# A change to a kernel

A Trainium2 kernel in Tile. Each change is traced through the code before it is run; then its result is given, and at the end why.

## The inputs

From the reference program:

~~~python
D_MODEL = 1024
BATCH = 1
SEQ = 1024
DEPTH = 2
N_MIXERS = 2
N_ATT_LAYERS = (DEPTH + 1) // N_MIXERS
N_HGRN_LAYERS = DEPTH // N_MIXERS
HEAD_DIM = 64
N_Q_HEADS = D_MODEL // HEAD_DIM
N_KV_HEADS = N_Q_HEADS // 4
GROUP = N_Q_HEADS // N_KV_HEADS
Q_DIM = N_Q_HEADS * HEAD_DIM
KV_DIM = N_KV_HEADS * HEAD_DIM
WINDOW = 128
ATT_BLOCK = 128
ROPE_DIM = HEAD_DIM // 4
ROPE_THETA = 500000.0
HGRN_EXPAND = 128
HGRN_HEADS = D_MODEL // HGRN_EXPAND
HGRN_KEY = HGRN_EXPAND
HGRN_VAL = D_MODEL // HGRN_HEADS
HGRN_KW = HGRN_HEADS * HGRN_KEY
HGRN_VW = HGRN_HEADS * HGRN_VAL
HGRN_IN_DIM = 3 * HGRN_KW + 2 * HGRN_VW
HGRN_CHUNK = 64
D_FF = -(-8 * D_MODEL // (3 * 256)) * 256
PLE_DIM = 256
ALPHA = (2 * DEPTH) ** 0.25
BETA = (8 * DEPTH) ** -0.25
LN_EPS = 1e-5
kernel_name = 'hybrid_swa_hgrn2_deepnorm_encoder'
_drawn_inputs = setup_inputs
def setup_inputs(seed: int = 0) -> dict:
    key = jax.random.key(seed)
    ks = jax.random.split(key, 17)
    f32 = jnp.float32
    D = D_MODEL
    def nrm(k, shape, scale):
        return jax.random.normal(k, shape, f32) * scale
    return {
        'x': nrm(ks[0], (BATCH, SEQ, D), 1.0),
        'p': nrm(ks[1], (DEPTH, BATCH, SEQ, PLE_DIM), 1.0),
        'att_w_qkv': nrm(ks[2], (N_ATT_LAYERS, D, Q_DIM + 2 * KV_DIM), D ** -0.5),
        'att_sink': nrm(ks[3], (N_ATT_LAYERS, N_Q_HEADS), 0.5),
        'att_w_o': nrm(ks[4], (N_ATT_LAYERS, Q_DIM, D), BETA * Q_DIM ** -0.5),
        'hgrn_w_in': nrm(ks[5], (N_HGRN_LAYERS, D, HGRN_IN_DIM), D ** -0.5),
        'hgrn_lb_logits': nrm(ks[6], (DEPTH, 2, HGRN_KW), 0.1),
        'hgrn_norm_g': 1.0 + nrm(ks[7], (N_HGRN_LAYERS, HGRN_VAL), 0.01),
        'hgrn_w_o': nrm(ks[8], (N_HGRN_LAYERS, HGRN_VW, D), BETA * HGRN_VW ** -0.5),
        'ln_mix_g': 1.0 + nrm(ks[9], (DEPTH, D), 0.01),
        'ln_mix_b': nrm(ks[10], (DEPTH, D), 0.01),
        'ffn_w_in': nrm(ks[11], (DEPTH, D, 2 * D_FF), D ** -0.5),
        'ffn_w_out': nrm(ks[12], (DEPTH, D_FF, D), BETA * D_FF ** -0.5),
        'ln_ffn_g': 1.0 + nrm(ks[13], (DEPTH, D), 0.01),
        'ln_ffn_b': nrm(ks[14], (DEPTH, D), 0.01),
        'ple_w_gate': nrm(ks[15], (DEPTH, D, D), D ** -0.5),
        'ple_w_proj': nrm(ks[16], (DEPTH, PLE_DIM, D), BETA * PLE_DIM ** -0.5),
    }
def setup_inputs(seed=0):
    import zlib
    import numpy as np
    out = dict(_drawn_inputs(seed))
    spreads = {}
    factors = {'att_sink': 8.0,
     'hgrn_lb_logits': 8.0,
     'hgrn_norm_g': 8.0,
     'ln_mix_g': 3.869,
     'ln_mix_b': 3.806,
     'ln_ffn_g': 3.998,
     'ln_ffn_b': 3.699}
    for name, (base, spread) in spreads.items():
        noise = np.random.default_rng([zlib.crc32(name.encode()), seed]).standard_normal(out[name].shape)
        drawn = base * np.exp(spread * noise) if base else spread * noise
        out[name] = jnp.asarray(drawn.astype(out[name].dtype))
    for name, factor in factors.items():
        out[name] = (out[name] * factor).astype(out[name].dtype)
    return out
~~~

## The kernel

This version passes the check below. Parts that the changes do not touch are left out, as marked.

~~~python
import math
import numpy as np
import concourse.bass as bass
from concourse import mybir
F32 = mybir.dt.float32
F32R = mybir.dt.float32r
U8 = mybir.dt.uint8
AF = mybir.ActivationFunctionType
ALU = mybir.AluOpType
PSUM = bass.MemoryType.PSUM
P = 128
S = 1024
D = 1024
KT = D // P
HALF = 512
NB = S // P
NQ, NKV, HD = 16, 4, 64
DFF = 2816
FT = DFF // P
NH = 8
ALPHA = math.sqrt(2.0)
EPS = 1e-5
FP = FT // 2
KH = KT // 2
AHEAD = 4
NA = 4
ORDER = [1, 2, 6, 7, 4, 5, 3]
def build(tc, xT, pT, wqkv, watt_o, whg, wvh, whg_o, wfi, wfo, wpg, wpp, sink, lbl, ngd, lnp,
# ... lines 29 to 31 left out
    def f32(ap):
        return ap.bitcast(F32)
    def view(tile, offset, dims):
        base = tile[:]
        return bass.AP(tensor=base.tensor, offset=offset, ap=[list(base.ap[0])] + [list(d) for d in dims])
    with (
        tc.tile_pool(name="const", bufs=1) as cp,
        tc.tile_pool(name="acts", bufs=48) as ap_,
        tc.tile_pool(name="wts", bufs=1) as wp,
        tc.tile_pool(name="tmp", bufs=1) as tp,
        tc.tile_pool(name="mmps", bufs=3, space=PSUM) as mp,
        tc.tile_pool(name="kept", bufs=1, space=bass.MemoryType.DRAM) as dp,
    ):
        idn = cp.tile([P, P], F32, name="idn")
        onef = cp.tile([P, P], F32, name="onef")
        dve.memset(onef, 1.0 / D)
        ones = cp.tile([P, P], F32R, name="ones")
        dve.tensor_copy(ones, onef)
        eps = cp.tile([P, 1], F32, name="eps")
        dve.memset(eps, EPS)
        lnt = cp.tile([P, 2, 2, 2, KT], F32, name="lnt")
        def A(name, dt=F32):
            return ap_.tile([P, HALF], dt, tag="a", name=name)
        def T(tag, name, bufs=2, dt=F32):
            return tp.tile([P, HALF], dt, tag=tag, bufs=bufs, name=name)
        def MM(name):
            return mp.tile([P, HALF], F32, tag="mm", name=name)
        def split(hi, lo, src, eng=None):
            act.copy(hi, src)
            (eng or dve).tensor_tensor(lo, src, f32(hi), op=ALU.subtract)
        def load_w(src, shape, name, eng=None):
            raw = wp.tile([P, 4 * P], F32, tag="raw", bufs=3, name=f"r_{name}")
            n = shape[0] * shape[1]
            sync.dma_start(raw[:, :n], src)
            hl = wp.tile([P, 2, 4 * P], F32R, tag="hl", bufs=5, name=f"w_{name}")
            split(hl[:, 0, :n], hl[:, 1, :n], raw[:, :n], eng)
            v = hl[:, :, :n].rearrange("p c (k m) -> p c k m", k=shape[0])
            return v[:, 0], v[:, 1]
        def chunks(nk):
            n = -(-nk // 4)
            return [(nk * i // n, nk * (i + 1) // n) for i in range(n)]
        def load_tile(w, m, nk, name, k0=0, eng=None):
            r = []
            for a, b in chunks(nk):
                e = eng[(a > 0) % len(eng)] if isinstance(eng, list) else eng
                wh, wl = load_w(w[m, :, (k0 + a) * P:(k0 + b) * P], (b - a, P), f"{name}_{m}_{a}", e)
                r += [(wh[:, i], wl[:, i]) for i in range(b - a)]
            return r
        def load_v(src, name, eng=None):
            r = []
            for a in range(0, KT, 2):
                wh, wl = load_w(src(a), (2, 2 * P), f"{name}{a}", eng)
                r += [(wh[:, i], wl[:, i]) for i in range(2)]
            return r
        def D_(tag):
            return dp.tile([P, HALF], F32, tag=tag, name=tag)
        plan, ready, at, begun = [], [], [0], [0]
        def will(key, fn, *args):
            plan.append((key, fn, args, None))
        def will2(key, begin, fn):
            plan.append((key, fn, (), begin))
        def fetch_w():
            if at[0] < len(plan):
                while begun[0] < min(at[0] + 3, len(plan)) and (begun[0] <= at[0] or plan[begun[0]][3]):
                    if plan[begun[0]][3]:
                        plan[begun[0]][3]()
                    begun[0] += 1
                key, fn, args, _ = plan[at[0]]
                ready.append((key, fn(*args)))
                at[0] += 1
        def take_w(*key, ahead=1):
            if not ready:
                fetch_w()
            k, w = ready.pop(0)
            assert k == key, (k, key)
            while len(ready) < ahead and at[0] < len(plan) and (not ready or plan[at[0]][3]):
                fetch_w()
            return w
        fx = {}
        def pair_of(raw, name, eng=None):
            hl = wp.tile([P, 2, HALF], F32R, tag="hl", bufs=5, name=name)
            split(hl[:, 0], hl[:, 1], raw, eng)
            return hl[:, 0], hl[:, 1]
        def blocks(hl):
            return [(hl[0][:, k * P:(k + 1) * P], hl[1][:, k * P:(k + 1) * P]) for k in range(4)]
        def get(src):
            raw = A("wraw")
            sync.dma_start(raw, src)
            return raw
        def sums(a, b, c, d):
            s3 = A("s3")
            pool.tensor_tensor(s3, a, c, op=ALU.subtract)
            pool.tensor_tensor(c, c, d, op=ALU.add)
            pool.tensor_tensor(a, c, a, op=ALU.subtract)
            pool.tensor_tensor(b, b, a, op=ALU.subtract)
            return s3, c, a, b
        def ffn_plan(li):
            steps = []
            def step(key, begin, fn):
                steps.append((key, begin or (lambda: None), fn))
            def w_src(f, c):
                return wfi[li][f, :, c * HALF:(c + 1) * HALF]
            def one(key, src):
                box = []
                step(key, lambda: box.append(get(src)), lambda: blocks(pair_of(box.pop(), "w1")))
            def head(f, st):
                def load():
                    st["r"] = [get(w_src(g, c)) for g in (f, FT + f) for c in range(2)]
                def first():
                    return blocks(pair_of(st["r"][0], "wp1"))
                def second():
                    r = blocks(pair_of(st["r"][1], "wp2"))
                    a11, a12, a21, a22 = st["r"]
                    st["a22"] = a22
                    st["s3"] = s3 = A("s3")
                    pool.tensor_tensor(s3, a11, a21, op=ALU.subtract)
                    tmp = A("s1")
                    pool.tensor_tensor(tmp, a21, a22, op=ALU.add)
                    st["s1"] = tmp
                    pool.tensor_tensor(a11, tmp, a11, op=ALU.subtract)
                    st["s2"] = a11
                    return r
                return load, first, second
            def mid_tail(f, st):
                def s4():
                    a12 = st["r"][1]
                    pool.tensor_tensor(a12, a12, st["s2"], op=ALU.subtract)
                    st["s4"] = a12
                    return blocks(pair_of(st["s2"], "wp6"))
                m = [(("w", f, 6), None, s4),
                     (("w", f, 5), None, lambda: blocks(pair_of(st["s1"], "wp5"))),
                     (("w", f, 7), None, lambda: blocks(pair_of(st["s3"], "wp7")))]
                t = [(("w", f, 4), None, lambda: blocks(pair_of(st["a22"], "wp4"))),
                     (("w", f, 3), None, lambda: blocks(pair_of(st["s4"], "wp3")))]
                return m, t
            for f in range(NA):
                one(("w", f, 1), w_src(f, 0))
                one(("w", f, 2), w_src(f, 1))
            tails = {}
            for f in range(FT):
                st = {}
                load, first, second = head(f, st)
                m, t = mid_tail(f, st)
                if f < NA:
                    def both(load=load, m=m, st=st):
                        load()
                        a11, a12, a21, a22 = st["r"]
                        st["a22"] = a22
                        st["s3"] = s3 = A("s3")
                        pool.tensor_tensor(s3, a11, a21, op=ALU.subtract)
                        st["s1"] = s1 = A("s1")
                        pool.tensor_tensor(s1, a21, a22, op=ALU.add)
                        pool.tensor_tensor(a11, s1, a11, op=ALU.subtract)
                        st["s2"] = a11
# ... lines 186 to 194 left out
            def out_src(p, k):
                if p == 1:
                    return wfo[li][2 * k, :, :HALF]
                if p == 2:
                    return wfo[li][2 * k + 1, :, :HALF]
                if p == 4:
                    return wfo[li][2 * k + 1, :, HALF:]
                return fx["sums"][p, k]
            for p in ORDER:
                for k in range(FP):
                    box = []
                    def begin(p=p, k=k, box=box):
                        box.append(get(out_src(p, k)))
                        box.append(get(fx["kept"][p, k]))
                    def fin(p=p, k=k, box=box):
                        w = blocks(pair_of(box[0], "wo", pool if p not in (7,) else None))
                        hl = fx["pool"].tile([P, 2, HALF], F32R, tag="x", bufs=16, name="hs")
                        split(hl[:, 0], hl[:, 1], box[1])
                        return w, (hl[:, 0], hl[:, 1])
                    step(("o", p, k), begin, fin)
            return steps
        def plan_all():
            def qkv(i):
                will(("qkv", i), load_tile, wqkv, i, KT, "qkv", 0, [dve,pool])
            def vatt():
                will(("v",), load_v, lambda a: wqkv[10 + a // 4, :, (a % 4) * 2 * P:(a % 4 + 2) * 2 * P], "v")
            for i in (8, 9):
                qkv(i)
            vatt()
            for i in range(8):
                qkv(i)
            vatt()
            for i in (8, 9, *range(8)):
                qkv(i)
            for h in range(2):
                for m in range(KT):
                    will(("ao", m), load_tile, watt_o, m, KT, "ao", 0, None if h else [dve, pool])
            def ffn(li):
                for key, begin, fn in ffn_plan(li):
                    will2(key, begin, fn)
                for h in range(2):
                    for m in range(KT):
                        will(("pp", m), load_tile, wpp[li], m, 2, "pp")
                        will(("pg", m), load_tile, wpg[li], m, KT, "pg")
            def z(i, n):
                will(("z", i, n), load_tile, whg, i * NH + n, KT, "hz", 0, pool)
            def load(n):
                if n % 2 == 0:
                    will(("hv", n // 2), load_v, lambda a: wvh[n // 2, :, a * 2 * P:(a + 2) * 2 * P], "hv", pool)
                for i in (1, 2, 0):
                    z(i, n)
            ffn(0)
            load(0)
            for n in range(NH):
                load(n)
                if n > 1:
                    z(3, n - 2)
                if n + 1 < NH:
                    load(n + 1)
                if n > 0:
                    z(3, n - 1)
                if n + 1 == NH:
                    z(3, n - 1)
            z(3, NH - 1)
            z(3, NH - 1)
            for h in range(2):
                for m in range(KT):
                    will(("ho", m), load_tile, whg_o, m, KT, "ho")
            ffn(1)
        def mm3(ps, w, x, start, stop, free=False):
            pe.matmul(ps, lhsT=w[0], rhs=x[0], start=start, stop=False, skip_group_check=free)
            pe.matmul(ps, lhsT=w[0], rhs=x[1], start=False, stop=False, skip_group_check=free)
            pe.matmul(ps, lhsT=w[1], rhs=x[0], start=False, stop=stop, skip_group_check=free)
        def chain(*gens):
            for g in gens:
                yield from g
        def lin_steps(w, xs, ps):
            for k, (wk, xk) in enumerate(zip(w, xs)):
                mm3(ps, wk, xk, k == 0, k == len(xs) - 1)
                if k % 2:
                    yield
        def lin(w, xs, name):
            ps = MM(name)
            yield from lin_steps(w, xs, ps)
            return ps
        def weave(main, side, ratio=1):
            due = 0.0
            for _ in main:
                due += ratio
                while due >= 1:
                    next(side, None)
                    due -= 1
            drain(side)
        def drain(gen):
            for _ in gen:
                pass
        def new_x(y, name):
            hi, lo = A(f"xh_{name}", F32R), A(f"xl_{name}", F32R)
            split(hi, lo, y, pool)
            return hi, lo
        def sum_in(s, y, m, yprev, eng=None):
            if m == 1:
                (eng or dve).tensor_tensor(s, yprev, y, op=ALU.add)
            elif m > 1:
                (dve if m == KT - 1 else eng or dve).tensor_tensor(s, s, y, op=ALU.add)
        def average(ps, one, src):
            hi, lo = T("t0", "avh", dt=F32R), T("t1", "avl", dt=F32R)
            split(hi, lo, src)
            pe.matmul(ps, lhsT=one, rhs=hi, start=True, stop=False)
            pe.matmul(ps, lhsT=one, rhs=lo, start=False, stop=True)
        def combine(Y, k):
            a, b, c, d = Y[k][0], Y[k][1], Y[k + KH][0], Y[k + KH][1]
            def keep(t, eng):
                hl = fx["pool"].tile([P, 2, HALF], F32R, tag="x", bufs=16, name="xc")
                split(hl[:, 0], hl[:, 1], t, eng)
                return hl[:, 0], hl[:, 1]
# ... lines 311 to 316 left out
            fx["x"][5].append(keep(t1, dve))
            fx["x"][7].append(keep(t3, dve))
            yield
            fx["x"][4].append(keep(t4, pool))
            hi, lo = A("xh22", F32R), A("xl22", F32R)
            split(hi, lo, d, dve)
            fx["x"][3].append((hi, lo))
            for m in (k, k + KH):
                for h in range(2):
                    sync.dma_start(fx["y"][m, h], Y[m][h])
            yield
        def layer_norm(ys, s, li, which, X, h, Y=None, bank=None):
            yield
            yield
            mu = (bank or MM)("mu")
            average(mu, ones, s)
            v = T("to", "v")
            for m in range(KT):
                dve.tensor_tensor(ys[m], ys[m], mu, op=ALU.subtract)
                if m == 0:
                    act.activation(v, ys[m], AF.Square)
                else:
                    sq = T("t0", "sq")
                    act.activation(sq, ys[m], AF.Square)
                    (pool if m % 2 else dve).tensor_tensor(v, v, sq, op=ALU.add)
                yield
            yield
            yield
            var = (bank or MM)("var")
            average(var, ones, v)
            rs = T("t1", "rs")
            act.activation(rs, var, AF.Sqrt, bias=eps[:, 0:1])
            for part in (rs[:, :HALF // 2], rs[:, HALF // 2:]):
                dve.reciprocal(part, part)
                yield
            mixed = which == 0 and h == 1
            for m in [m + i for m in range(KH) for i in (0, KH)] if mixed else range(KT):
                dve.tensor_tensor(ys[m], ys[m], rs, op=ALU.mult)
                act.activation(ys[m], ys[m], AF.Identity, bias=lnt[:, li, which, 1, m:m + 1],
                               scale=lnt[:, li, which, 0, m:m + 1])
                if not mixed:
                    X[m][h] = new_x(ys[m], f"{li}{which}{m}{h}")
                elif m >= KH:
                    yield from combine(Y, m - KH)
                yield
        def attention(X, Y):
            with (
                tc.tile_pool(name="qp", bufs=1) as qp,
                tc.tile_pool(name="aps", bufs=1, space=PSUM) as aps,
            ):
                am = qp.tile([P, 3 * P], F32, bufs=1, name="am")
                snk = qp.tile([P, 4, 4], F32, name="snk")
                rt = {}
                def rope_tab(h):
                    rt[h] = [T("to", f"rt{i}{h}") for i in range(2)]
                    for i in range(2):
                        sync.dma_start(rt[h][i], rope[h, :, i])
                perm = [(i + 8) % 16 if i < 16 else i for i in range(32)]
                def rotate(ps, h, hi, lo):
                    sw = T("t0", "sw")
                    dve.stream_shuffle(sw, ps, perm)
                    pool.tensor_tensor(sw, sw, rt[h][1], op=ALU.mult)
                    a = T("t1", "ra")
                    dve.tensor_tensor(a, ps, rt[h][0], op=ALU.mult)
                    dve.tensor_tensor(a, a, sw, op=ALU.add)
                    split(hi, lo, a, pool)
                Kt = [[None, None], [None, None]]
                Km = [None, None]
                V = [None] * NB
                Q = [[None, None], [None, None]]
                def xs(h):
                    return [X[k][h] for k in range(KT)]
                def k_proj(h):
                    for j in range(2):
                        ps = yield from lin(take_w("qkv", 8 + j), xs(h), "kps")
                        Kt[j][h] = (A(f"kh{j}{h}", F32R), A(f"kl{j}{h}", F32R))
                        rotate(ps, h, *Kt[j][h])
                def k_mid():
                    for j in range(2):
                        Km[j] = (A(f"kmh{j}", F32R), A(f"kml{j}", F32R))
                        for i in range(2):
                            pool.tensor_copy(Km[j][i][:, :2 * P], f32(Kt[j][0][i][:, 2 * P:]))
                            pool.tensor_copy(Km[j][i][:, 2 * P:], f32(Kt[j][1][i][:, :2 * P]))
                def q_proj(j, h):
                    Q[j][h] = (qp.tile([P, 4, HALF], F32R, tag="q", bufs=8, name=f"qh{j}{h}"),
                               qp.tile([P, 4, HALF], F32R, tag="q", bufs=8, name=f"ql{j}{h}"))
                    for t in range(4):
                        ps = yield from lin(take_w("qkv", 4 * j + t), xs(h), "qps")
                        rotate(ps, h, Q[j][h][0][:, t], Q[j][h][1][:, t])
# ... lines 406 to 423 left out
                def scores(b, j):
# ... lines 425 to 433 left out
                    mx = tp.tile([P, 2, 4], F32, tag="mx", bufs=3, name="mx")
                    early = j == 0 and b < 3
                    if early:
                        pq = [qp.tile([P, 4, HALF], F32, tag="q", bufs=8, name=f"pq{r}") for r in range(2)]
# ... lines 438 to 440 left out
                    for t in range(4):
                        yield
                        sp = [aps.tile([P, 3 * P], F32, tag="s", bufs=2, name=f"s{i}") for i in range(2)]
# ... lines 444 to 454 left out
                    ng = tp.tile([P, 2, 4], F32, tag="ng", bufs=2, name="ng")
                    dve.tensor_scalar_mul(ng, mx, -1.0)
                    es = tp.tile([P, 2, 4], F32, tag="es", bufs=2, name="es")
                    dve.tensor_tensor(es, sk, mx, op=ALU.subtract)
                    act.activation(es, es, AF.Exp)
                    den = tp.tile([P, 2, 4], F32, tag="den", bufs=2, name="den")
# ... lines 461 to 471 left out
                def values(b, j, kbs, ss):
# ... lines 473 to 476 left out
                    def add_in(r, i, kb, ph, pl):
                        vt = V[kb][:, 2 * j + r].rearrange("p c d -> p (c d)")
                        pe.matmul(op, lhsT=vt, rhs=ph, start=i == 0, stop=False)
                        pe.matmul(op, lhsT=vt, rhs=pl, start=False, stop=i == n - 1)
                        if i == n - 1:
                            d_, s_ = (slice(0, 64), slice(64, 128)) if r == 0 else (slice(64, 128), slice(0, 64))
                            act.copy(of[d_], op[s_])
                            dve.tensor_tensor(of[d_], of[d_], op[d_], op=ALU.add)
                    for r in range(2):
                        for i, kb in enumerate(kbs):
                            yield
                            tps = aps.tile([P, HALF], F32, tag="pt", bufs=2, name="tps")
# ... lines 489 to 492 left out
                            if i == 0:
                                op = aps.tile([P, HALF], F32, tag="o", bufs=1, name="o")
# ... lines 495 to 511 left out
                def both(a, b):
                    live = [a, b]
                    while live:
                        for g in list(live):
                            if next(g, 0) == 0:
                                live.remove(g)
                        yield
                seen = set()
                def groups(gs):
                    prev = None
                    for g in gs:
                        box = []
                        def first(g=g, box=box):
                            box.append((yield from scores(*g)))
                        if prev is None:
# ... lines 527 to 572 left out
        def ffn_ple(li, X, Y, pend):
            with (
                tc.tile_pool(name="hp", bufs=16) as hp,
                tc.tile_pool(name="fps", bufs=5, space=PSUM) as fps,
            ):
                fx["pool"] = hp
                fx["y"] = {(m, h): D_(f"y{m}{h}") for m in range(KT) for h in range(2)}
                fx["kept"] = {(p, k): D_(f"h{p}_{k}") for p in ORDER for k in range(FP)}
                fx["sums"] = {(p, k): D_(f"w{p}_{k}") for p in (3, 5, 6, 7) for k in range(FP)}
                xs = fx["x"] = {p: [] for p in (3, 4, 5, 6, 7)}
                xs[1] = [X[k][0] for k in range(KH)]
                xs[2] = [X[k + KH][0] for k in range(KH)]
                u1s, g0s = {}, {}
                lag = []
                def bank(name):
                    return fps.tile([P, HALF], F32, tag="f", name=name)
                def times(ps, f, p, start):
                    w = take_w("w", f, p, ahead=AHEAD)
                    for k in range(KH):
                        mm3(ps, w[k], xs[p][k], start and k == 0, k == KH - 1, True)
                        if k % 2:
                            yield
                def early(f):
                    x = bank("xa")
                    yield from times(x, f, 1, True)
                    u1 = u1s[f] = A("u1")
                    act.copy(u1, x)
                    z = bank("za")
                    yield from times(z, f, 2, True)
                    g0s[f] = g0 = A("g0")
                    dve.tensor_tensor(g0, u1, z, op=ALU.add)
                    act.activation(g0, g0, AF.Silu)
                def head(f, st):
                    x = st["x"] = bank("x")
                    yield from times(x, f, 1, True)
                    u1 = T("t0", "u1")
                    act.copy(u1, x)
                    z = MM("z")
                    yield from times(z, f, 2, True)
                    g0 = st["g0"] = A("g0")
                    dve.tensor_tensor(g0, u1, z, op=ALU.add)
# ... lines 614 to 618 left out
                    def out(t):
                        if u1 is None:
                            act.copy(t, x)
                        else:
                            dve.tensor_tensor(t, u1, x, op=ALU.add)
# ... lines 624 to 630 left out
                def tail(f, st):
                    x, z, u2, u3 = (st[n] for n in ("x", "z", "u2", "u3"))
                    yield from times(x, f, 4, False)
                    if f in u1s:
                        up = T("to", "up")
                        dve.tensor_tensor(up, u1s[f], x, op=ALU.add)
                        h0 = g0s[f]
                        dve.tensor_tensor(h0, h0, up, op=ALU.mult)
                    else:
                        h0 = st["g0"]
                        act.activation(h0, h0, AF.Silu)
                        dve.tensor_tensor(h0, h0, x, op=ALU.mult)
                    yield from times(z, f, 3, False)
                    h1 = A("h1")
                    dve.tensor_tensor(h1, u2, z, op=ALU.add)
                    act.activation(h1, h1, AF.Silu)
                    dve.tensor_tensor(h1, h1, u3, op=ALU.mult)
                    st["h"] = h0, h1
                def spill(k, sa, sb):
                    (a, b), (c, d) = sa["h"], sb["h"]
                    t3, t2, t4 = A("th3"), A("th2"), A("th4")
                    pool.tensor_tensor(t3, d, b, op=ALU.subtract)
                    pool.tensor_tensor(b, b, a, op=ALU.subtract)
                    pool.tensor_tensor(t2, d, b, op=ALU.subtract)
                    pool.tensor_tensor(t4, c, t2, op=ALU.subtract)
                    lag.append([(fx["kept"][p, k], t) for p, t in zip(ORDER, (a, c, t2, t3, t4, b, d))])
                def w_sums(k):
                    e, o = wfo[li][2 * k], wfo[li][2 * k + 1]
                    a, b, c, d = get(e[:, :HALF]), get(o[:, :HALF]), get(e[:, HALF:]), get(o[:, HALF:])
                    s3, s1, s2, s4 = sums(a, b, c, d)
                    lag.append([(fx["sums"][p, k], t) for p, t in ((7, s3), (5, s1), (6, s2), (3, s4))])
                def store(n=0):
                    while len(lag) > n:
                        for dst, src in lag.pop(0):
                            sync.dma_start(dst, src)
                def matmuls_in():
                    sts = {}
                    for f in range(FT):
                        st = sts[f] = {}
                        if f >= NA:
                            yield from head(f, st)
                        if f:
                            yield from tail(f - 1, sts[f - 1])
                        store()
                        yield from mid(f, st)
                        if f % 2 == 0 and f:
                            spill(f // 2 - 1, sts.pop(f - 2), sts.pop(f - 1))
                        elif f % 2:
                            w_sums(f // 2)
                    yield from tail(FT - 1, sts[FT - 1])
                    store()
                    spill(FP - 1, sts[FT - 2], sts[FT - 1])
                    store()
                def matmuls_out():
                    s = {}
                    for m in range(KT):
                        for h in range(2):
                            Y[m][h] = A(f"y{m}{h}")
                    for m0, h in ((0, 0), (0, 1), (KH, 1), (KH, 0)):
                        for m in range(m0, m0 + KH):
                            sync.dma_start(Y[m][h], fx["y"][m, h])
                    xb, zb = [], []
                    def done(p, i):
# ... lines 694 to 720 left out
                    def sum_up(h, m):
                        n = order[h].index(m)
                        if n == 0:
                            s[h] = T("to", f"s{h}")
                        sum_in(s[h], Y[m][h], n, Y[order[h][0]][h], pool)
                    for p in ORDER:
                        if p == 1:
                            xb[:] = [bank("ox") for _ in range(4)]
                        elif p in (2, 5):
                            zb[:] = [bank("oz"), *(MM("oz") for _ in range(3))]
                        into = xb if p in (1, 6, 7, 4) else zb
                        for k in range(FP):
                            w, hh = take_w("o", p, k, ahead=AHEAD - 1)
                            for i in range(4):
                                mm3(into[i], w[i], hh, p in (1, 2, 5) and k == 0, k == FP - 1, True)
                                if k == FP - 1:
                                    done(p, i)
                            yield
                            yield
                        if p == 4:
                            xb.clear()
                            norms[0] = layer_norm([Y[m][0] for m in range(KT)], s[0], li, 1, X, 0, None, bank)
                            yield "half"
                    norms[1] = layer_norm([Y[m][1] for m in range(KT)], s[1], li, 1, X, 1, None, bank)
                def ple(h):
                    pv = []
                    for k in range(2):
                        raw = T("t1", "praw")
                        sync.dma_start(raw, pT[li, k * P:(k + 1) * P, h * HALF:(h + 1) * HALF])
                        hl = hp.tile([P, 2, HALF], F32R, tag="x", name=f"p{k}{h}")
                        split(hl[:, 0], hl[:, 1], raw)
                        pv.append((hl[:, 0], hl[:, 1]))
                    xs = [X[k][h] for k in range(KT)]
                    for m in range(KT):
                        wpr = take_w("pp", m)
                        pr = fps.tile([P, HALF], F32, tag="f", name="pr")
                        for k in range(2):
                            mm3(pr, wpr[k], pv[k], k == 0, k == 1)
                        yield
                        ps = yield from lin(take_w("pg", m), xs, "pgps")
                        sg = T("t0", "psg")
                        end = li == 1 and m == KT - 1
                        w = HALF // 2 if end else HALF
                        for a in range(0, HALF, w):
                            c = slice(a, a + w)
                            act.activation(sg[:, c], ps[:, c], AF.Sigmoid)
                            dve.tensor_tensor(sg[:, c], sg[:, c], pr[:, c], op=ALU.mult)
                            (dve if end else pool).tensor_tensor(Y[m][h][:, c], Y[m][h][:, c], sg[:, c], op=ALU.add)
                            if li == 1:
                                sync.dma_start(outT[m * P:(m + 1) * P, h * HALF + a:h * HALF + a + w], Y[m][h][:, c])
                def renew(h):
                    for m in range(KT):
                        X[m][h] = new_x(Y[m][h], f"n{m}{h}")
                        yield
                norms = {}
                def all_early():
                    for f in range(NA):
                        yield from early(f)
                weave(all_early(), pend, 2)
                drain(matmuls_in())
                out = matmuls_out()
                while next(out) != "half":
                    pass
                weave(out, norms[0], 0.9)
                weave(ple(0), norms[1], 0.7)
                if li == 1:
                    drain(ple(1))
                    return None
                weave(ple(1), renew(0), 1)
                return renew(1)
        def hgrn(X, Y, pend):
            O = [[None, None] for _ in range(NH)]
            with (
                tc.tile_pool(name="gp", bufs=2) as gp,
                tc.tile_pool(name="gps", bufs=1, space=PSUM) as gps,
            ):
                hm = gp.tile([P, 8, P], U8, bufs=1, name="hm")
# ... lines 798 to 801 left out
                ng = gp.tile([P, 1], F32, bufs=1, name="ng")
                sync.dma_start(ng, ngd)
                onev = gp.tile([P, P], F32R, bufs=1, name="onev")
                dve.tensor_scalar_mul(onev, onef, float(D))
                lg = gp.tile([P, 2, 2, NH], F32, bufs=1, name="lg")
                sync.dma_start(lg, lbl)
                lm = gp.tile([P, 2, NH], F32, bufs=1, name="lm")
# ... lines 809 to 816 left out
                lb = gp.tile([P, 2, NH], F32, bufs=1, name="lb")
                dve.tensor_tensor(lb, lg[:, 0], lg[:, 1], op=ALU.add)
                dve.tensor_tensor(lb, lb, lg[:, 0], op=ALU.subtract)
                lbm = gp.tile([P, 2, NH], F32, bufs=1, name="lbm")
                dve.tensor_scalar_sub(lbm, lb, 1.0)
                om = gp.tile([P, 2, NH], F32, bufs=1, name="om")
                dve.tensor_scalar(om, lb, -1.0, 1.0, ALU.mult, ALU.add)
                st = {}
                V = {}
                def G(tag, name, bufs, shape=(2, HALF)):
                    return gp.tile([P, *shape], F32, tag=tag, bufs=bufs, name=name)
                def aux(name):
                    return gps.tile([P, HALF], F32, tag="aux", bufs=3, name=name)
                def v_proj(pr, h):
                    w = take_w("hv", pr)
                    vt = V[pr, h] = G("v", f"v{pr}{h}", 3, (4, 2 * P))
# ... lines 833 to 844 left out
                def z(i, n, h):
                    xs = [X[k][h] for k in range(KT)]
                    ps = yield from lin(take_w("z", i, n), xs, "zps")
                    sg = T("t0", "sg")
                    act.activation(sg, ps, AF.Sigmoid)
                    return ps, sg
                def gate(n, h):
                    ps, sg = yield from z(3, n, h)
                    dve.tensor_tensor(sg, sg, ps, op=ALU.mult)
                    dve.scalar_tensor_tensor(O[n][h], O[n][h], ng[:, 0:1], sg, ALU.mult, ALU.mult)
# ... lines 855 to 868 left out
                def levels(n, h):
# ... lines 870 to 872 left out
                    lv = gps.tile([P, 4, P], F32, tag="lv", bufs=2, name="lv0")
# ... lines 874 to 879 left out
                    for l in range(7):
                        B = 1 << l
                        lv = gps.tile([P, 4, P], F32, tag="lv", bufs=2, name=f"lv{l + 1}")
# ... lines 883 to 904 left out
                        if l == 6:
                            dst = t["t128"] = gp.tile([P, 2, 4], F32, tag="t128", bufs=3, name=f"tt{n}{h}")
# ... lines 907 to 912 left out
                def states(n, h):
# ... lines 914 to 917 left out
                    U = []
                    for d in range(2):
# ... lines 920 to 929 left out
                        if d == 0:
                            for c in range(4):
                                if c < 3:
                                    dst = Ss[:, 0, c + 1]
                                elif h == 0:
                                    S1 = t["Snext"] = gp.tile([P, P], F32, tag="Sn", bufs=2, name="Sn")
# ... lines 936 to 985 left out
                def load(n, h):
                    if n % 2 == 0:
                        yield from v_proj(n // 2, h)
                    yield from proj(n, h)
                def work(n, h):
                    if h == 0 and n > 0:
                        yield from out(n - 1, 0)
                    yield from levels(n, h)
                    yield from states(n, h)
                    if h == 1 and n + 1 < NH:
                        yield from out(n, 1)
                weave(load(0, 0), pend, 0.75)
                for n in range(NH):
                    def main0():
                        yield from load(n, 1)
                        if n > 1:
                            yield from gate(n - 2, 0)
                    def main1():
                        if n + 1 < NH:
                            yield from load(n + 1, 0)
                        if n > 0:
                            yield from gate(n - 1, 1)
                        if n + 1 == NH:
                            yield from gate(n - 1, 0)
# ... lines 1010 to 1014 left out
                def split_o(n, h):
                    tag = slots[h][n]
                    if tag:
                        hl = gp.tile([P, 2, HALF], F32R, tag=tag, bufs=count[tag], name=f"oh{n}{h}")
                        hi, lo = hl[:, 0], hl[:, 1]
                    else:
                        hi, lo = A(f"ohh{n}{h}", F32R), A(f"ohl{n}{h}", F32R)
                    split(hi, lo, O[n][h])
                    oh[h].append((hi, lo))
                def splits(h, a, b):
                    for n in range(a, b):
                        split_o(n, h)
                        yield
                norms = {}
                def out_proj(h):
                    s = T("to", "s")
                    ys = []
                    for m in range(KT):
                        ps = yield from lin(take_w("ho", m), oh[h], "hops")
                        y = Y[m][h] = A(f"hy{m}{h}")
                        dve.scalar_tensor_tensor(y, f32(X[m][h][0]), ALPHA, ps, ALU.mult, ALU.add)
                        dve.scalar_tensor_tensor(y, f32(X[m][h][1]), ALPHA, y, ALU.mult, ALU.add)
                        sum_in(s, y, m, ys[-1] if ys else None, pool)
                        ys.append(y)
                    norms[h] = layer_norm(ys, s, 1, 0, X, h, Y)
# ... lines 1040 to 1045 left out
        X = [[None, None] for _ in range(KT)]
        Y = [[None, None] for _ in range(KT)]
        def fetch_x(h, k):
            raw = A("xraw")
            sync.dma_start(raw, xT[k * P:(k + 1) * P, h * HALF:(h + 1) * HALF])
            return raw
        def split_x(h, k, raw):
            X[k][h] = A(f"x0h{k}{h}", F32R), A(f"x0l{k}{h}", F32R)
            split(*X[k][h], raw)
        pend = attention(X, Y)
        pend = ffn_ple(0, X, Y, pend)
        pend = hgrn(X, Y, pend)
        ffn_ple(1, X, Y, pend)
def _tiles(w):
    k, m = w.shape
    return w.reshape(k // P, P, m // P, P).transpose(2, 1, 0, 3).reshape(m // P, P, k)
def _head_order():
    return [h for j in range(2) for t in range(4) for h in (8 * j + t, 8 * j + 4 + t)]
# ... lines 1064 to 1078 left out
        pT=inp["p"][:, 0].transpose(0, 2, 1),
# ... lines 1080 to 1086 left out
        wpg=np.stack([_tiles(w) for w in inp["ple_w_gate"]]),
        wpp=np.stack([_tiles(w) for w in inp["ple_w_proj"]]),
# ... lines 1089 to 1113 left out
def kernel(**inputs):
# ... lines 1115 to 1119 left out
    for name, a in _layout({k: np.asarray(v) for k, v in inputs.items()}).items():
        arrays[f"in_{name}_dram"] = a
        args.append(nc.dram_tensor(f"in_{name}_dram", a.shape, mybir.dt.from_np(a.dtype), kind="ExternalInput").ap())
    args.append(nc.dram_tensor("out_0_dram", (D, S), F32, kind="ExternalOutput").ap())
# ... lines 1124 to 1128 left out
~~~

## The check

Each version is built for the chip and then run in the instruction-level simulator with its race detector on. The run must end, and the outputs must be finite and agree with the reference within bounds. A version can fail by a data race, a semaphore race, a deadlock, NaN or inf, wrong values, a read of memory that it has not written, or a refusal by the build. The simulator fills memory that was never written with NaN and refuses most reads of bytes that still belong to an earlier tile. Tile gives a tile its slot at its first write; tiles of one tag take their slots in the order in which the code first writes them, while other ready work may be reordered; a deadlock over slots is found when the kernel is built.

## Change 1, to the kernel above

~~~diff
--- before.py
+++ after.py
@@ -167,6 +167,18 @@
             for f in range(NA):
                 one(("w", f, 1), w_src(f, 0))
                 one(("w", f, 2), w_src(f, 1))
+                if f == 1:
+                    for m in range(KT):
+                        box = []
+                        def begin(m=m, box=box):
+                            raw = wp.tile([P, 4 * P], F32, tag="raw", bufs=3, name="r_pp")
+                            sync.dma_start(raw[:, :2 * P], wpp[li][m])
+                            box.append(raw)
+                        def fin(box=box):
+                            hl = wp.tile([P, 2, HALF], F32R, tag="hl", bufs=5, name="w_pp")
+                            split(hl[:, 0, :2 * P], hl[:, 1, :2 * P], box[0][:, :2 * P])
+                            return [tuple(hl[:, i, k * P:(k + 1) * P] for i in range(2)) for k in range(2)]
+                        step(("pp", m), begin, fin)
             tails = {}
             for f in range(FT):
                 st = {}
@@ -207,10 +219,12 @@
                         box.append(get(out_src(p, k)))
                         box.append(get(fx["kept"][p, k]))
                     def fin(p=p, k=k, box=box):
-                        w = blocks(pair_of(box[0], "wo", pool if p not in (7,) else None))
-                        hl = fx["pool"].tile([P, 2, HALF], F32R, tag="x", bufs=16, name="hs")
-                        split(hl[:, 0], hl[:, 1], box[1])
-                        return w, (hl[:, 0], hl[:, 1])
+                        r = []
+                        for raw, eng, name in ((box[0], pool, "wo"), (box[1], dve, "hs")):
+                            hl = fx["pool"].tile([P, 2, HALF], F32R, tag="x", bufs=16, name=name)
+                            split(hl[:, 0], hl[:, 1], raw, eng)
+                            r.append((hl[:, 0], hl[:, 1]))
+                        return blocks(r[0]), r[1]
                     step(("o", p, k), begin, fin)
             return steps
         def plan_all():
@@ -234,8 +248,19 @@
                     will2(key, begin, fn)
                 for h in range(2):
                     for m in range(KT):
-                        will(("pp", m), load_tile, wpp[li], m, 2, "pp")
-                        will(("pg", m), load_tile, wpg[li], m, KT, "pg")
+                        box = []
+                        def begin(m=m, box=box):
+                            raw = fx["pool"].tile([P, 2, HALF], F32, tag="x", bufs=16, name="r_pg")
+                            sync.dma_start(raw.rearrange("p c n -> p (c n)"), wpg[li][m])
+                            box.append(raw)
+                        def fin(box=box):
+                            r = []
+                            for c in range(2):
+                                hl = fx["pool"].tile([P, 2, HALF], F32R, tag="x", bufs=16, name="w_pg")
+                                split(hl[:, 0], hl[:, 1], box[0][:, c])
+                                r += blocks((hl[:, 0], hl[:, 1]))
+                            return r
+                        will2(("pg", m), begin, fin)
             def z(i, n):
                 will(("z", i, n), load_tile, whg, i * NH + n, KT, "hz", 0, pool)
             def load(n):
@@ -323,17 +348,23 @@
             fx["x"][3].append((hi, lo))
             for m in (k, k + KH):
                 for h in range(2):
-                    sync.dma_start(fx["y"][m, h], Y[m][h])
+                    act.dma_start(fx["y"][m, h], Y[m][h])
             yield
         def layer_norm(ys, s, li, which, X, h, Y=None, bank=None):
             yield
             yield
             mu = (bank or MM)("mu")
             average(mu, ones, s)
-            v = T("to", "v")
+            mixed = which == 0 and h == 1
+            v = None if mixed else T("to", "v")
+            var = (bank or MM)("var") if mixed else None
             for m in range(KT):
                 dve.tensor_tensor(ys[m], ys[m], mu, op=ALU.subtract)
-                if m == 0:
+                if mixed:
+                    sq = T("t0", "sq")
+                    act.activation(sq, ys[m], AF.Square)
+                    pe.matmul(var, lhsT=onef, rhs=sq, start=m == 0, stop=m == KT - 1)
+                elif m == 0:
                     act.activation(v, ys[m], AF.Square)
                 else:
                     sq = T("t0", "sq")
@@ -342,14 +373,14 @@
                 yield
             yield
             yield
-            var = (bank or MM)("var")
-            average(var, ones, v)
+            if not mixed:
+                var = (bank or MM)("var")
+                average(var, ones, v)
             rs = T("t1", "rs")
             act.activation(rs, var, AF.Sqrt, bias=eps[:, 0:1])
             for part in (rs[:, :HALF // 2], rs[:, HALF // 2:]):
                 dve.reciprocal(part, part)
                 yield
-            mixed = which == 0 and h == 1
             for m in [m + i for m in range(KH) for i in (0, KH)] if mixed else range(KT):
                 dve.tensor_tensor(ys[m], ys[m], rs, op=ALU.mult)
                 act.activation(ys[m], ys[m], AF.Identity, bias=lnt[:, li, which, 1, m:m + 1],
@@ -578,6 +609,7 @@
                 fx["pool"] = hp
                 fx["y"] = {(m, h): D_(f"y{m}{h}") for m in range(KT) for h in range(2)}
                 fx["kept"] = {(p, k): D_(f"h{p}_{k}") for p in ORDER for k in range(FP)}
+                fx["pr"] = {(m, h): D_(f"pr{m}{h}") for m in range(KT) for h in range(2)}
                 fx["sums"] = {(p, k): D_(f"w{p}_{k}") for p in (3, 5, 6, 7) for k in range(FP)}
                 xs = fx["x"] = {p: [] for p in (3, 4, 5, 6, 7)}
                 xs[1] = [X[k][0] for k in range(KH)]
@@ -662,7 +694,7 @@
                 def store(n=0):
                     while len(lag) > n:
                         for dst, src in lag.pop(0):
-                            sync.dma_start(dst, src)
+                            act.dma_start(dst, src)
                 def matmuls_in():
                     sts = {}
                     for f in range(FT):
@@ -679,8 +711,8 @@
                             w_sums(f // 2)
                     yield from tail(FT - 1, sts[FT - 1])
                     store()
-                    spill(FP - 1, sts[FT - 2], sts[FT - 1])
-                    store()
+                    late.append(lambda: spill(FP - 1, sts[FT - 2], sts[FT - 1]))
+                late = []
                 def matmuls_out():
                     s = {}
                     for m in range(KT):
@@ -730,7 +762,11 @@
                             zb[:] = [bank("oz"), *(MM("oz") for _ in range(3))]
                         into = xb if p in (1, 6, 7, 4) else zb
                         for k in range(FP):
-                            w, hh = take_w("o", p, k, ahead=AHEAD - 1)
+                            if p == 1 and k == 1:
+                                late.pop()()
+                            if p == 1 and k == 4:
+                                store()
+                            w, hh = take_w("o", p, k, ahead=6)
                             for i in range(4):
                                 mm3(into[i], w[i], hh, p in (1, 2, 5) and k == 0, k == FP - 1, True)
                                 if k == FP - 1:
@@ -742,22 +778,32 @@
                             norms[0] = layer_norm([Y[m][0] for m in range(KT)], s[0], li, 1, X, 0, None, bank)
                             yield "half"
                     norms[1] = layer_norm([Y[m][1] for m in range(KT)], s[1], li, 1, X, 1, None, bank)
+                def shares():
+                    pv = {}
+                    for h in range(2):
+                        for k in range(2):
+                            raw = A("praw")
+                            sync.dma_start(raw, pT[li, k * P:(k + 1) * P, h * HALF:(h + 1) * HALF])
+                            hl = hp.tile([P, 2, HALF], F32R, tag="x", bufs=16, name=f"p{k}{h}")
+                            split(hl[:, 0], hl[:, 1], raw)
+                            pv[k, h] = hl[:, 0], hl[:, 1]
+                    yield
+                    for m in range(KT):
+                        w = take_w("pp", m, ahead=3)
+                        for h in range(2):
+                            ps = bank("pr")
+                            for k in range(2):
+                                mm3(ps, w[k], pv[k, h], k == 0, k == 1)
+                            yield
+                            t = A("prs")
+                            act.copy(t, ps)
+                            act.dma_start(fx["pr"][m, h], t)
                 def ple(h):
-                    pv = []
-                    for k in range(2):
-                        raw = T("t1", "praw")
-                        sync.dma_start(raw, pT[li, k * P:(k + 1) * P, h * HALF:(h + 1) * HALF])
-                        hl = hp.tile([P, 2, HALF], F32R, tag="x", name=f"p{k}{h}")
-                        split(hl[:, 0], hl[:, 1], raw)
-                        pv.append((hl[:, 0], hl[:, 1]))
                     xs = [X[k][h] for k in range(KT)]
                     for m in range(KT):
-                        wpr = take_w("pp", m)
-                        pr = fps.tile([P, HALF], F32, tag="f", name="pr")
-                        for k in range(2):
-                            mm3(pr, wpr[k], pv[k], k == 0, k == 1)
-                        yield
-                        ps = yield from lin(take_w("pg", m), xs, "pgps")
+                        pr = T("t1", "pr")
+                        sync.dma_start(pr, fx["pr"][m, h])
+                        ps = yield from lin(take_w("pg", m, ahead=2), xs, "pgps")
                         sg = T("t0", "psg")
                         end = li == 1 and m == KT - 1
                         w = HALF // 2 if end else HALF
@@ -775,8 +821,10 @@
                 norms = {}
                 def all_early():
                     for f in range(NA):
+                        if f == 2:
+                            yield from shares()
                         yield from early(f)
-                weave(all_early(), pend, 2)
+                weave(all_early(), pend, 1)
                 drain(matmuls_in())
                 out = matmuls_out()
                 while next(out) != "half":
~~~

### Trace

1. Hunks in the diff's order.
 - `ffn_plan`: eight `("pp", m)` steps after the `f == 1` pair, using `wp` tags "raw" (3 slots) and "hl" (5).
 - `fin` of the "o" steps: both operands now take tag "x" (16 slots) in `fx["pool"]`.
 - `plan_all`: the per-half "pp" entries go; "pg" becomes `will2` with raw and split tiles in "x".
 - `combine`: the spill of Y moves to the act queue.
 - `layer_norm`: the mixed case sums squares in PSUM with `onef`; `var` is taken early from MM.
 - `fx["pr"]`: 16 new DRAM tiles.
 - `store`: act queue.
 - `matmuls_in`: the last `spill` is deferred through `late`, with its `store()`.
 - `matmuls_out`: `late` is called at p=1, k=1, `store()` at k=4, and `ahead` rises from 3 to 6.
 - `shares`/`ple`: the projection is computed early and kept in DRAM.
 - `weave(all_early(), pend, 1)`, with `shares` before `early(2)`.

2. Do the plan keys still match their takes? The plan runs (w,0,1), (w,0,2), (w,1,1), (w,1,2), pp 0 to 7, (w,2,1) and onwards. `all_early` takes `early(0)`, `early(1)`, the eight pp keys, then `early(2)`. `ple` takes only "pg", eight times for each half, and the plan holds two passes of eight. The assertion `k == key` holds.

3. Can the pp raws exhaust "raw"? `fetch_w` begins entries up to `at[0] + 2`, so three raws are open at most. The next begin comes after the `fin` of the oldest, whose split is the last reader of that slot. The DMA fills columns 0 to 255, and `box[0][:, :2 * P]` reads just those. Closed.

4. The mixed variance: `pe.matmul(var, lhsT=onef, rhs=sq, start=m == 0, stop=m == KT - 1)`. Both operands are fp32 in SBUF, the output is one [128, 512] fp32 bank, and `onef` holds 1/D. Does another group open in that bank? `mu` and `var` are separate MM tiles out of three slots, while `early` and `shares` use `bank`, which belongs to `fps`. The Trainium skill says a matmul with `first_mm` clears bits over its whole bank and quadrants; only this group lives in that bank. The sum over eight tiles times 1/D is the same quantity that `average` gave. Nothing wrong here.

5. Does "x" run short when `shares` takes four slots for `pv`? `all_early` has yielded about eight times by then, and `pend` has two opening yields, eight in the square loop, two more and two for the reciprocal halves before any `combine`. So the pv tiles are written before most `keep` tiles, and their last readers are the pp matmuls of m=7, which depend on no `keep`. Parts of `combine` are left out, so an exact count is not formed. No cycle shows.

6. `fx["pr"]`: `shares` issues `act.dma_start(fx["pr"][m, h], t)` for every m and h before `ple` reads that key. Both are in program order on one DRAM tile, so the tracked dependency orders them across the two queues.

7. Now the deferred spill. Who writes `fx["kept"][p, 10]`? FP is 11, so the last spill has k=10. `spill` issues no DMA; it ends in `lag.append([(fx["kept"][p, k], t) ...])`. The only issuer is `store`, and the printed calls after the deferral are just `if p == 1 and k == 4: store()`. The former order had `store()` before `matmuls_out` began.
 Who reads it? The begin of `("o", 1, 10)` does `box.append(get(fx["kept"][p, k]))`, where `get` issues `sync.dma_start(raw, src)` at once. Is that begin called before k=4?

8. Run `take_w` by hand, numbering the "o" entries of p=1 from 0.
 - The last `times` call takes ("w", 21, 3) with `ahead=AHEAD`, which is 4. Afterwards `ready` holds o0 to o3, and fetching o3 begins through o5. Those kept tiles were stored during `matmuls_in`.
 - k=0: o0 is popped and o1 to o3 remain. With `ahead=6`, o4, o5 and o6 are fetched. Fetching o6 has `at` at 6, so `begun[0] < at[0] + 3` begins through o8.
 - k=1: `late.pop()()` runs the spill, which fills `lag` and issues no DMA. Then o1 is popped, o7 is fetched, and o9 is begun. Is kept[1, 9] written? It came from `spill(9, ...)` at f=20 and was flushed by the loop's `store()` at f=21. Fine.
 - k=2: o2 is popped, o8 is fetched with `at` at 8, and the limit 11 begins o10. That calls `get(fx["kept"][1, 10])`.
 - k=3: o9 is fetched and o11, that is (p=2, k=0), is begun.
 - k=4: `store()` finally issues the write of kept[1, 10].
 The read comes two trips before its write in program order.

9. Could something else have flushed `lag` between k=1 and k=2? The loop body there is `take_w`, four `mm3` and two yields. `done` is called only when `k == FP - 1`, so its hidden body does not matter. The consumer `while next(out) != "half": pass` calls no `store`. Could the begin be held back? Its condition `begun[0] <= at[0] or plan[begun[0]][3]` is true, because `will2` gives every "o" entry a begin.

10. Does dependency tracking repair this? It orders accesses as the code records them. A read recorded first becomes a read with no earlier writer, and the later store becomes a write after that read. The tile h1_10 has bufs=1 and is created afresh by `D_` in each `ffn_ple`; for li=0 nothing at all has written it. The fetched tile is then split into the moving operand of o10, so the data really is consumed.

11. Remaining places. kept[p, 10] for the other p is read only at later "o" entries, begun no earlier than fetches well past o11, after the store at k=4. The `sums` tiles are flushed by the `store()` after the last `tail`. For "x", six ready entries hold twelve slots and the current one two, within 16. `pg` begins come after all "o" entries, so `fx["pool"]` is the current pool.

12. Weighing: the one fault is certain on every schedule, since it lies in trace order. The load of `kept[1, 10]` precedes the only write of that tile. In the first FFN this is a read of DRAM bytes that were never written. The forecast is a refusal as an unwritten read; NaN downstream, or a rejection while building, are the lesser alternatives for the same fault.

Verdict before the run: it reads memory that it has not written, or goes out of bounds (chance of passing: 4 in 100).

### Result

The version produced NaN or inf.

~~~text
NonfiniteError: h1_10_4390 has 65536 nan elements, 100%
~~~

## Trying a fix

Step 8 found this fault. The tile `h1_10_4390` is `kept[1, 10]`, and its 65536 NaN elements are all of 128 by 512. The `store()` at k=4 must precede the begin in `take_w` at k=2. Moving it to k=2 keeps the deferred `spill` and `ahead=6`.

~~~diff
--- before.py
+++ after.py
@@ -765,5 +765,5 @@
                             if p == 1 and k == 1:
                                 late.pop()()
-                            if p == 1 and k == 4:
+                            if p == 1 and k == 2:
                                 store()
                             w, hh = take_w("o", p, k, ahead=6)
~~~

At k=2 `store()` records the writes of all seven `kept[p, 10]` tiles before `take_w` begins o10, so its load depends on a write. The spill remains at k=1, and no tile or slot is added. The loads of `kept[1, 10]` now wait for its store, which needs none of them. The remaining risk is a second fault further on, in the `pg` loads, the `pr` tiles or left-out lines, hidden by the early stop. Chance of passing: 85 in 100.

The patched version passed the check.

The pass confirms that storing at k=2, before that trip's `take_w`, gives the load of `kept[1, 10]` its data; the patched version was not run on a chip. It cures the fault. The gap between the `spill` and its `store()` shrinks from three trips to one. No trip is left over: a deeper `ahead` would need an earlier store. No run tested the other hunks alone.

## Why change 1 failed

The deciding rule is that a load must follow its producer in program order, and the code shows where that breaks: `spill` issues no DMA, it appends to `lag`, and `store()` issues the DMAs. Dependency tracking cannot turn a write recorded later into the source of an earlier read. In the kernel before the change, `store()` followed the last `spill` before `matmuls_out` began. A chip (not run) would be harmed: o10's moving operand would be whatever those DRAM bytes held.

The trace in hindsight. Cause right, form of failure wrong. Step 8 decided it, and recounted, its figures hold. Step 12's "a refusal as an unwritten read" is false: the run ended in a NonfiniteError that names the tile itself, while the step had ranked NaN, and that only downstream, as a lesser alternative. The result settles that doubt, and also that the build did not reject the read-before-write. Step 5 rested partly on left-out lines of `combine` and formed no exact count; the patched version's pass clears its slot doubt, since a deadlock over slots is found when the kernel is built. Step 11 is false where it puts the `pg` begins after all "o" entries: fetching o75, with `at` at 75, already begins the first `pg` raw tile, in tag "x". Its count of fourteen slots leaves these raws out; at the trip that takes o71, two current tiles, ten ready ones, three raws and the two splits of the first `pg` make seventeen, so one split must wait for o71's matmuls. The patched version keeps those lines and passes, so this is a wait and no deadlock, and the step's conclusion about `fx["pool"]` holds.

To carry over. When a DRAM spill is deferred or the prefetch depth of its readers grows, find where the prefetcher issues the first load of each spilled tile. The call that issues that tile's store, not the call that queues it, must come earlier in program order, also within one trip.
